# A change to a kernel

A Trainium2 kernel in Tile. Each change is traced through the code before it is run; then its result is given, and at the end why.

## The inputs

From the reference program:

~~~python
D_MODEL = 1024
BATCH = 1
SEQ = 1024
DEPTH = 1
CTX_LEN = 256
GRID_W = 64
N_HEADS = 8
QK_NOPE_DIM = 128
QK_ROPE_DIM = 64
V_HEAD_DIM = 128
Q_RANK = 384
KV_RANK = 256
ROPE_AXIS_DIM = QK_ROPE_DIM // 2
ROPE_BASE = 10000.0
Q_BLOCK = 128
S5_WIDTH = D_MODEL // 2
S5_GROUP = 16
S5_GROUPS = S5_WIDTH // S5_GROUP
S5_STATE = 64
S5_DT_MIN = 1e-3
S5_DT_MAX = 1e-1
PEER_HEADS = 8
PEER_N_KEYS = 128
PEER_EXPERTS = PEER_N_KEYS * PEER_N_KEYS
PEER_TOPK = 16
PEER_QUERY_DIM = 256
PEER_HALF = PEER_QUERY_DIM // 2
TOKEN_BLOCK = 128
IN_SPLIT_POINTS = (Q_RANK, Q_RANK + KV_RANK, Q_RANK + KV_RANK + QK_ROPE_DIM, Q_RANK + KV_RANK + QK_ROPE_DIM + S5_WIDTH, Q_RANK + KV_RANK + QK_ROPE_DIM + S5_WIDTH + D_MODEL)
IN_WIDTH = Q_RANK + KV_RANK + QK_ROPE_DIM + S5_WIDTH + 2 * D_MODEL
DEEPNORM_ALPHA = (2.0 * DEPTH) ** 0.25
DEEPNORM_BETA = (8.0 * DEPTH) ** -0.25
LN_EPS = 1e-6
N_MOD = 6
kernel_name = 'hybrid_mla_s5_peer_dit_block'
~~~

The reference program's inputs, by name, type and shape:

~~~text
x: float32 [1, 1024, 1024]
c: float32 [1, 1024]
ctx: float32 [1, 256, 1024]
c_ctx: float32 [1024]
w_mod: float32 [1, 1024, 6144]
b_mod: float32 [1, 6144]
w_in: float32 [1, 1024, 3264]
q_norm_g: float32 [1, 384]
kv_norm_g: float32 [1, 256]
w_uq: float32 [1, 384, 1536]
w_ukv: float32 [1, 256, 2048]
s5_a_re: float32 [1, 2, 32, 64]
s5_a_im: float32 [1, 2, 32, 64]
s5_log_dt: float32 [1, 2, 32]
s5_b_re: float32 [1, 2, 32, 64, 16]
s5_b_im: float32 [1, 2, 32, 64, 16]
s5_c_re: float32 [1, 2, 32, 16, 64]
s5_c_im: float32 [1, 2, 32, 16, 64]
s5_d: float32 [1, 512]
w_glu: float32 [1, 512, 2048]
w_out: float32 [1, 1024, 1024]
ln1_g: float32 [1, 1024]
ln1_b: float32 [1, 1024]
peer_wq: float32 [1, 1024, 2048]
peer_keys: float32 [1, 8, 2, 128, 128]
peer_u: float32 [1, 16384, 1024]
peer_v: float32 [1, 16384, 1024]
ln2_g: float32 [1, 1024]
ln2_b: float32 [1, 1024]
~~~

## The kernel

This version passes the check below. Parts that the changes do not touch are left out, as marked.

~~~python
import math
from contextlib import ExitStack
import concourse.bass as bass
import concourse.tile as tile
from concourse import mybir
from concourse._compat import with_exitstack
F32 = mybir.dt.float32
F32R = mybir.dt.float32r
I32 = mybir.dt.int32
U32 = mybir.dt.uint32
AF = mybir.ActivationFunctionType
ALU = mybir.AluOpType
AX = mybir.AxisListType
PSUM = bass.MemoryType.PSUM
MUL, ADD, SUB = ALU.mult, ALU.add, ALU.subtract
D = 1024
NL = 8
NT = 10
KEYS = 1280
EXPERTS = 16384
EPS = 1e-6
ALPHA = 2.0 ** 0.25
SCALE = 192.0 ** -0.5
GC1 = 0.044715
GC2 = math.sqrt(2.0 / math.pi)
# ... lines 26 to 42 stand in the diff
    nc = tc.nc
    V, S, PE, GP, SY = nc.vector, nc.scalar, nc.tensor, nc.gpsimd, nc.sync
    def dump(name, ap):
        if dbg and name in dbg:
            SY.dma_start(dbg[name], ap)
    def pool(name, bufs=1, side=None, space=None):
        kw = {"name": name, "bufs": bufs}
        if side:
            kw["side"] = side
# ... lines 52 to 57 stand in the diff
        if flip[0]:
            if scale is None:
                S.copy(o, i)
            else:
                S.activation(o, i, func=AF.Copy, scale=scale)
        elif scale is None:
            V.tensor_copy(o, i)
        else:
            V.tensor_scalar(o, i, scale, None, op0=MUL)
# ... lines 67 to 76 stand in the diff
    v_d = tc.dram_tile([8, 128, NT, 128], F32, name="v_d")
    sg_d = tc.dram_tile([NL, 128, 4, 128], F32, name="sg_d")
    mod_d = tc.dram_tile([4, D], F32, name="mod_d")
    us_d = tc.dram_tile([4, 128, 8, 192], F32, name="us_d")
    kd_d = [tc.dram_tile([240, 64], F32, name="kd_d%d" % q) for q in range(8)]
# ... lines 82 to 89 stand in the diff
        v = P.tile(n, F32, tag="rs_v" + u, name="rs_v")
        V.tensor_scalar(v, var, mul, eps, op0=MUL, op1=ADD)
        y = P.tile(n, F32, tag="rs_y" + u, name="rs_y")
        t = P.tile(n, F32, tag="rs_t" + u, name="rs_t")
        V.tensor_scalar(y.bitcast(I32), v.bitcast(I32), 1, None, op0=ALU.logical_shift_right)
        V.tensor_scalar(y.bitcast(I32), y.bitcast(I32), -1, 0x5F3759DF, op0=MUL, op1=ADD)
        for _ in range(3):
# ... lines 97 to 104 left out
    def normalize(xs, u="", P=None):
        n = len(xs)
        P = P or cols
        u += str(n) if n > 1 else ""
        mv = P.tile([128, n, 2], F32, tag="bn_a" + u, name="bn_a")
        for j, x in enumerate(xs):
            st = P.tile([128, 2, 6], F32, tag="bn_s" + u, name="bn_s")
            for i in range(2):
                V.bn_stats(st[:, i, :], x[:, i * 512:(i + 1) * 512])
            V.bn_aggr(mv[:, j, :], st)
# ... lines 115 to 119 left out
    def transpose8(x, put, tag="tp"):
        for h in range(2):
            pt = bank(tag, "tp", (128, 4, 128))
            for j in range(4):
                k = 4 * h + j
                PE.transpose(pt[:, j, :], x[:, k * 128:(k + 1) * 128], eye)
            put(h, pt)
    kpe_h = const.tile([128, KEYS], F32R, tag="kpe_h", name="kpe_h")
    kpe_l = const.tile([64, KEYS], F32R, tag="kpe_l", name="kpe_l")
    sil = const.tile([128, 8, 2], F32, tag="sil", name="sil")
    qng = const.tile([128, 3], F32, tag="qng", name="qng")
    W = pool("W")
    last = [None]
    def wload(src, shape):
# ... lines 134 to 139 left out
        flat = " ".join(names)
        v = t[:, 0:n] if len(shape) == 2 else t[:, 0:n].rearrange(f"p ({flat}) -> p {flat}", **dims)
        last[0] = SY.dma_start(v, src)
# ... lines 143 to 146 left out
    psum = pool("psum", space=PSUM)
    def bank(tag, name, shape=(128, 512)):
        return psum.tile(list(shape), F32, tag=tag, bufs={"tp": 1, "S": 3}.get(tag, 2), name=name)
    def split(hi, lo, x):
        S.copy(hi, x)
        V.tensor_tensor(lo, x, hi.bitcast(F32), op=SUB)
# ... lines 153 to 160 left out
    S.activation(sil, ccT, func=AF.Tanh, scale=0.5)
    V.scalar_tensor_tensor(sil, sil, 1.0, ccT, op0=ADD, op1=MUL)
    V.tensor_scalar(sil, sil, 0.5, None, op0=MUL)
    def c32(tag, p=None):
        return (p or s5).tile([128, 32], F32, tag=tag, name=tag)
    are, aim, ldt = c32("are"), c32("aim"), c32("ldt")
# ... lines 167 to 202 left out
    def project(n):
# ... lines 204 to 212 left out
        def put(h, pt, hm=hm, cond=cond):
# ... lines 214 to 240 left out
        V.tensor_scalar(kf, kr, 1.4426950408889634, MAGIC, op0=MUL, op1=ADD)
        V.tensor_scalar(kf, kf, MAGIC, None, op0=SUB)
        V.scalar_tensor_tensor(kr, kf, -0.693359375, kr, op0=MUL, op1=ADD)
        V.scalar_tensor_tensor(kr, kf, 2.12194440e-4, kr, op0=MUL, op1=ADD)
        V.tensor_scalar(kf, kf, 127.0, None, op0=ADD)
        V.tensor_copy(ki, kf)
        V.tensor_scalar(ki, ki, 23, None, op0=ALU.logical_shift_left)
# ... lines 248 to 251 left out
        V.tensor_tensor(o, pw2, ki.bitcast(F32), op=MUL)
    dtt, mag, ang = c32("dtt"), c32("mag"), c32("ang")
    exp_of(dtt, ldt)
    V.tensor_tensor(mag, are, dtt, op=MUL)
    exp_of(mag, mag)
    V.tensor_tensor(ang, aim, dtt, op=MUL)
    V.tensor_scalar(kf, ang, 1.0 / (2 * math.pi), MAGIC, op0=MUL, op1=ADD)
    V.tensor_scalar(kf, kf, MAGIC, None, op0=SUB)
# ... lines 260 to 263 left out
    S.activation(usn, ang, func=AF.Sin)
    S.activation(ucs, ang, func=AF.Sin, scale=0.5)
    V.tensor_tensor(ucs, ucs, ucs, op=MUL)
# ... lines 267 to 281 left out
        V.tensor_tensor(sq[0], r, r, op=MUL)
        V.tensor_tensor(sq[1], i, i, op=MUL)
        V.tensor_tensor(sq[2], r, i, op=MUL)
        V.tensor_tensor(r, sq[0], sq[1], op=SUB)
        V.tensor_tensor(i, sq[2], sq[2], op=ADD)
    for _ in range(3):
        csquare(u8r, u8i)
        V.tensor_tensor(r8, r8, r8, op=MUL)
# ... lines 290 to 318 left out
    V.tensor_tensor(den, are, are, op=MUL)
    V.tensor_tensor(t1, aim, aim, op=MUL)
    V.tensor_tensor(den, den, t1, op=ADD)
    V.reciprocal(den, den)
    V.tensor_scalar(am1, pwr[:, 1, :], -1.0, None, op0=ADD)
    V.tensor_tensor(fr, am1, are, op=MUL)
    V.tensor_tensor(t1, pwi[:, 1, :], aim, op=MUL)
    V.tensor_tensor(fr, fr, t1, op=ADD)
    V.tensor_tensor(fr, fr, den, op=MUL)
    V.tensor_tensor(fi, pwi[:, 1, :], are, op=MUL)
    V.tensor_tensor(t1, am1, aim, op=MUL)
    V.tensor_tensor(fi, fi, t1, op=SUB)
    V.tensor_tensor(fi, fi, den, op=MUL)
# ... lines 332 to 349 left out
    def s5_build(q):
# ... lines 351 to 358 left out
        V.tensor_tensor(Er, pr4, br4, op=MUL)
        V.tensor_tensor(Et, pi4, bi4, op=MUL)
        V.tensor_tensor(Er, Er, Et, op=SUB)
        V.tensor_tensor(Ei, pr4, bi4, op=MUL)
        V.tensor_tensor(Et, pi4, br4, op=MUL)
        V.tensor_tensor(Ei, Ei, Et, op=ADD)
        ks = s5.tile([128, 3, 64], F32, tag="ks", name="ks")
        for d, cols_ in ((0, ((0, 0), (64, 7))), (64, ((0, 0),))):
            rows = slice(d, d + 64)
            ps = bank("tp", "pk")
# ... lines 369 to 388 left out
        for i, E in ((0, Er), (1, Ei)):
            pp = bank("tp", "pp", (128, 4, 128))
# ... lines 391 to 400 left out
        GP.tensor_tensor(Rr, pr4, cr4, op=MUL)
        GP.tensor_tensor(Et8, pi4, cn4, op=MUL)
        GP.tensor_tensor(Rr, Rr, Et8, op=ADD)
        GP.tensor_tensor(Ri, pr4, cn4, op=MUL)
        GP.tensor_tensor(Et8, pi4, cr4, op=MUL)
        GP.tensor_tensor(Ri, Ri, Et8, op=SUB)
# ... lines 407 to 423 left out
    def s5_states(q, t):
        t["st"] = []
        for i in range(2):
            Pm = t["P"][i]
            st = s5.tile([128, 4, 160], F32, tag="st%d" % i, bufs=2, name="st")
# ... lines 429 to 436 left out
    def s5_out(q, t):
        g0 = 4 * q
        phr, phi = t["ph"]
        sr, si = t["st"]
        T, Rm = t["T"], t["R"]
# ... lines 442 to 445 left out
        gi = s5.tile([128, 4, 160], F32, tag="gi", bufs=2, name="gi")
        S.copy(dec, r8[:, g0:g0 + 4].unsqueeze(2).to_broadcast([128, 4, 160]))
        S.copy(dec[:, :, 0:1], zero4)
        V.tensor_tensor(w1t, sr, phr, op=MUL)
        V.tensor_tensor(w2t, si, phi, op=MUL)
        V.tensor_tensor(gr, w1t, w2t, op=ADD)
        V.tensor_tensor(w1t, si, phr, op=MUL)
        V.tensor_tensor(w2t, sr, phi, op=MUL)
        V.tensor_tensor(gi, w1t, w2t, op=SUB)
        f2 = "p g j -> p (g j)"
        for o, g in ((sr, gr), (si, gi)):
            V.tensor_tensor_scan(out=o.rearrange(f2), data0=dec.rearrange(f2), data1=g.rearrange(f2), initial=0.0,
                                 op0=MUL, op1=ADD)
        Hr, Hi = gr[:, :, 0:128], gi[:, :, 0:128]
        e = slice(31, 159)
# ... lines 461 to 466 left out
        pY = bank("acc", "pY", (128, 4, 8, 16))
# ... lines 468 to 471 left out
        S.copy(yv, pY.rearrange("p g l c -> p l g c"))
# ... lines 473 to 476 left out
        S.activation(z, yf, func=AF.Square)
        V.tensor_scalar(z, z, GC1, 1.0, op0=MUL, op1=ADD)
        V.tensor_tensor(z, z, yf, op=MUL)
        S.activation(z, z, func=AF.Tanh, scale=GC2)
        V.scalar_tensor_tensor(z, z, 1.0, yf, op0=ADD, op1=MUL)
        lo = 64 * (q % 2)
        for h in range(2):
            pt = bank("acc", "ptg", (128, 4, 128))
            zt = s5.tile([64, 4, 128], F32, tag="zt", bufs=1, name="zt")
            for j in range(4):
# ... lines 487 to 501 stand in the diff
    w1b = [wload(a["w_in1"][:, k:k + 4, 0:384], [128, 4, 384]) for k in (0, 4)]
    wk = [wload(a["w_ukv"][:, k, :], [128, 2048]) for k in range(2)]
    U = s5.tile([128, 32, 192], F32, tag="U", name="U")
    ul = us_d.rearrange("b (g c) l j -> l c (b g) j", c=16)
    for l in range(8):
        SY.dma_start(U[16 * l:16 * l + 16], ul[l])
    SY.dma_start(qng, a["q_norm_g"])
    kng = pre.tile([128, 2], F32, tag="kng", name="kng")
    SY.dma_start(kng, a["kv_norm_g"])
    ropt = pre.tile([128, 8, 128], F32, tag="ropt", name="ropt")
    SY.dma_start(ropt, a["rope_tok"])
    def compress(n):
# ... lines 514 to 516 left out
        SY.dma_start(hm.rearrange("p a b -> p (a b)"), hm_d[n])
        pb = bank("mm", "pb")
# ... lines 519 to 521 left out
        junk = pre.tile([128, 256], F32, tag="junk", name="junk")
        ss = cols.tile([128, 1], F32, tag="ss", name="ss")
        S.activation(junk, pb[:, 0:256], func=AF.Square, accum_out=ss)
# ... lines 525 to 527 left out
        if ctxt:
            S.copy(nrm[:, 256:320], pb[:, 256:320])
            S.copy(nrm[:, 320:384], pb[:, 256:320])
        else:
# ... lines 532 to 534 left out
            S.copy(nrm[:, 320:384], nrm[:, 256:320])
        pt = bank("S", "pt2", (128, 4, 128))
        for j in range(3):
            PE.transpose(pt[:, j, :], nrm[:, j * 128:(j + 1) * 128], eye)
        ko = n * 128
        for j in range(2):
            S.activation(ckvT[:, j, ko:ko + 128], pt[:, j, :], func=AF.Copy, scale=kng[:, j:j + 1])
        S.copy(kpe_h[:, ko:ko + 128], pt[:, 2, :])
        V.tensor_tensor(kpe_l[:, ko:ko + 128], pt[0:64, 2, :], kpe_h[0:64, ko:ko + 128].bitcast(F32), op=SUB)
    def values(n):
        for h in range(2):
            ps = bank("mm", "pv")
            for k in range(2):
                PE.matmul(ps, ckvT[:, k, n * 128:(n + 1) * 128], wk[k][:, 1024 + h * 512:1536 + h * 512],
                          start=(k == 0), stop=(k == 1))
            vt = pre.tile([128, 512], F32, tag="kv", bufs=3, name="vt")
            S.copy(vt, ps)
            S.dma_start(v_d[4 * h:4 * h + 4, :, n, :].rearrange("h p d -> p h d"), vt.rearrange("p (h d) -> p h d", h=4))
    def keys(h, c0, c1):
        ps = bank("mm", "pk")
        for k in range(2):
            PE.matmul(ps[:, 0:c1 - c0], wk[k][:, h * 128:(h + 1) * 128], ckvT[:, k, c0:c1],
                      start=(k == 0), stop=(k == 1))
        kt = pre.tile([128, 512], F32, tag="kv", bufs=3, name="kt")
        S.copy(kt[:, 0:c1 - c0], ps[:, 0:c1 - c0])
        S.dma_start(k_d[h, :, c0:c1], kt[:, 0:c1 - c0])
    for n in range(NT):
        if n < 8:
            s5_states(n, parts[n])
        if n < 7:
# ... lines 565 to 572 stand in the diff
        for c, n0, n1 in ((0, 4, 8), (1, 8, 10)):
            if n0 <= n < n1:
                for h in range(8 * (n - n0) // (n1 - n0), 8 * (n - n0 + 1) // (n1 - n0)):
                    keys(h, 512 * c, 512 * c + 512)
    values(NT - 1)
# ... lines 578 to 583 left out
    dump("sg", sg_d)
    s5.release()
    pre.release()
    def modulation_rows(M):
        rows = M.tile([128, 512], F32, tag="rows", name="rows")
        brow = M.tile([128, 512], F32, tag="brow", name="brow")
        for r in range(2):
            ps = bank("acc", "pr")
            for j in range(4):
                SY.dma_start(brow[32 * j:32 * j + 1, :], a["b_row"][r, j:j + 1, :])
            for k in range(8):
                wt = wload(a["w_mod_b"][r, k], [128, 4, 512])
                for j in range(4):
                    PE.matmul(ps[32 * j:32 * j + 1, :], sil[:, k, 0:1], wt[:, j, :],
                              start=(k == 0), stop=(k == 7), tile_position=(0, 32 * j))
                yield
            for j in range(4):
                row = 2 * r + j // 2
                sl = slice(32 * j, 32 * j + 1)
                V.scalar_tensor_tensor(rows[sl, :], ps[sl, :], 1.0 if row == 2 else 0.0, brow[sl, :],
                                       op0=ADD, op1=ADD)
                SY.dma_start(mod_d[row:row + 1, (j % 2) * 512:(j % 2) * 512 + 512], rows[sl, :])
    if stop == "pre":
        psum.release()
        W.release()
        cols.release()
        const.release()
        return
    R = {}
    def open_retrieval():
        R["pp"] = pp = pool("pp", side="right")
        R["rows"] = pool("rows", bufs=RB, side="right")
        R["diag"] = [pp.tile([128, 4, 4, 32], F32, tag="diag%d" % i, name="diag") for i in range(2)]
        for d in R["diag"]:
            V.memset(d, 0.0)
    def fin(i, P):
        t = P.tile([128, D], F32, tag="fin", name="fin")
        SY.dma_start(t, (mod_d[3], a["ln2_g"], a["ln2_b"])[i].partition_broadcast(128))
        return t
    def attention(A, grp, att):
        nt = len(grp)
        ntok = 128 * nt
# ... lines 626 to 631 left out
        for i, l in enumerate(grp):
# ... lines 633 to 643 left out
            pt = bank("tp", "ptc", (128, 4, 128))
# ... lines 645 to 649 left out
        A = pool("A")
        late = []
        def finish(P, sm3, vt, i, h):
# ... lines 653 to 656 left out
            for b0, b1 in ((0, 4), (4, 8), (8, 10)):
                pt = bank("tp", "pt", (128, 4, 128))
# ... lines 659 to 665 left out
        for pr in range(4):
# ... lines 667 to 671 left out
            for j in (2, 3, 0, 1):
                ps = bank("mm", "pq")
                for k in range(3):
                    PE.matmul(ps[:, 0:ntok], wq[:, k, j * 128:(j + 1) * 128], cqT[:, k, :], start=(k == 0), stop=(k == 2))
                if j < 2:
                    qh = A.tile([128, ntok], F32R, tag="qnh", bufs=2, name="qnh")
# ... lines 678 to 685 left out
            for hh in range(2):
                h = 2 * pr + hh
                lo = 64 * hh
                st = A.tile([128, ntok], F32R, tag="qst", bufs=2, name="qst")
# ... lines 690 to 699 left out
                vt = A.tile([128, NT, 128], F32, tag="vt", bufs=2, name="vh")
                SY.dma_start(vt, v_d[h])
                qh, ql = qn[hh]
                for i in range(nt):
# ... lines 704 to 706 left out
                    for c in range(3):
                        c0, w = 512 * c, (512 if c < 2 else 256)
                        cs = slice(c0, c0 + w)
                        ps = bank("S", "pS")[:, 0:w]
# ... lines 711 to 721 left out
                    P = A.tile([128, KEYS], F32, tag="P", bufs=2, name="P")
                    sm3 = cols.tile([128, 3], F32, tag="sm3", name="sm3")
                    for c in range(3):
                        c0, w = 512 * c, (512 if c < 2 else 256)
                        S.activation(P[:, c0:c0 + w], pS[c], func=AF.Exp, scale=SCALE, bias=mb,
                                     accum_out=sm3[:, c:c + 1])
# ... lines 728 to 736 left out
    def gates(A, grp, att):
        nt = len(grp)
        hmT, sgT = [], []
        for i, l in enumerate(grp):
            hmT.append(A.tile([128, 8, 128], F32, tag="hmT%d" % i, name="hmT"))
            SY.dma_start(hmT[i].rearrange("p a b -> p (a b)"), hm_d[l + 2])
            sgT.append(A.tile([128, 4, 128], F32, tag="sgT%d" % i, name="sgT"))
            SY.dma_start(sgT[i].rearrange("p a b -> p (a b)"), sg_d[l].rearrange("p a b -> p (a b)"))
        for j in range(4):
            cs = slice(j * 256, (j + 1) * 256)
# ... lines 747 to 765 left out
    def close(B, H, grp, mT):
        nt = len(grp)
        def table(src):
# ... lines 769 to 772 left out
        for i, l in enumerate(grp):
            xs.append(B.tile([128, D], F32, tag="x%d" % i, name="xr"))
            SY.dma_start(xs[i], a["x"][l])
        ga = table(mod_d[0])
        ws = [wload(a["w_out"][j], [128, 8, 256]) for j in range(4)]
        tabs = [ga] + [table(t) for t in (a["ln1_g"], a["ln1_b"], mod_d[2], mod_d[1])]
        h2T = []
        C = pool("C", bufs=3)
        for i, l in enumerate(grp):
            x = xs[i]
            for j in range(4):
                cs = slice(j * 256, (j + 1) * 256)
                ps = bank("mm", "po")
                for k in range(8):
                    PE.matmul(ps[:, 0:256], mT[i][:, k, :], ws[j][:, k, :], start=(k == 0), stop=(k == 7))
                t = B.tile([128, 256], F32, tag="ot", bufs=2, name="ot")
                V.tensor_tensor(t, ps[:, 0:256], tabs[0][:, cs], op=MUL)
                V.scalar_tensor_tensor(x[:, cs], x[:, cs], ALPHA, t, op0=MUL, op1=ADD)
# ... lines 791 to 794 left out
            h2T.append(H.tile([128, 8, 128], F32, tag="h2T%d" % i, name="h2T"))
# ... lines 796 to 798 left out
            if l not in DENSE:
                S.dma_start(h2_d[l], x)
            def put(h, pt, i=i):
                evac(h2T[i][:, 4 * h:4 * h + 4, :], pt)
            transpose8(x, put)
            if l in DENSE:
                S.dma_start(h2T_d[l], h2T[i].rearrange("p k t -> p (k t)"))
        C.release()
        return h2T
    def route(gi, grp, H, h2T):
        B = pool("T%d" % gi, side="right")
        nt = len(grp)
        ntok = 128 * nt
        V16 = [B.tile([128, 16, 16], F32, tag="V16_%d" % i, name="V16") for i in range(nt)]
        I16 = [B.tile([128, 16, 16], U32, tag="I16_%d" % i, name="I16") for i in range(nt)]
# ... lines 814 to 817 left out
            V.max(out=vals[:, 8:16], in_=alt)
            V.max_index(out=idx[:, 8:16], in_max=vals[:, 8:16], in_values=alt)
        TS = [B.tile([128, 8, 16], F32, tag="TS%d" % i, name="TS") for i in range(nt)]
        TP = [B.tile([128, 8, 16], U32, tag="TP%d" % i, name="TP") for i in range(nt)]
        ef = [B.tile([128, 128], F32, tag="ef%d" % i, name="ef") for i in range(nt)]
# ... lines 823 to 830 stand in the diff
            cs = slice(64 * half, 64 * half + 64)
            sif = B.tile([128, 4, 2, 16], F32, tag="sif", name="sif")
            V.tensor_copy(sif.rearrange("p h z k -> p (h z) k"), I16[i][:, 8 * half:8 * half + 8])
            pi = B.tile([128, 2, 4, 16], U32, tag="pi", name="pi")
            pf = pi.bitcast(F32)
            V.tensor_scalar(pi[:, 0], TP[i][:, hs], 4, None, op0=ALU.logical_shift_right)
# ... lines 837 to 843 stand in the diff
                    V.tensor_tensor(oh, io, pf[:, z, p].unsqueeze(3).to_broadcast(sh4), op=ALU.is_equal)
                    V.tensor_tensor(oh, oh, sif[:, p, z, :].unsqueeze(2).to_broadcast(sh4), op=MUL)
                    V.tensor_reduce(ev[:, z, p], oh, axis=AX.X, op=ADD)
            V.scalar_tensor_tensor(ef[i][:, cs], ev[:, 0].rearrange("p h k -> p (h k)"), 128.0,
                                   ev[:, 1].rearrange("p h k -> p (h k)"), op0=MUL, op1=ADD)
            g = res[grp[i]][3][:, cs]
            gv = g.rearrange("p (h k) -> p h k", k=16)
            V.tensor_tensor(gv, TS[i][:, hs], TS[i][:, hs, 0:1].to_broadcast([128, 4, 16]), op=SUB)
            S.activation(g, g, func=AF.Exp)
            gs = cols.tile([128, 4], F32, tag="gs", name="gs")
            V.tensor_reduce(gs, gv, axis=AX.X, op=ADD)
# ... lines 855 to 861 stand in the diff
            res[grp[i]][1].append(ei)
        for h in range(8):
            wq2 = wload(a["peer_wq"][h], [128, 2, 8, 128])
            kt2 = B.tile([128, 2, 128], F32, tag="keysT", bufs=2, name="keysT")
            SY.dma_start(kt2, a["keysT"][:, 2 * h:2 * h + 2, :])
            for z in range(2):
                hz = 2 * h + z
                ps = bank("mm", "pqr")
                for i in range(nt):
# ... lines 871 to 877 stand in the diff
                    PE.matmul(pz[:, 0:128], qh[:, i * 128:(i + 1) * 128], kt2[:, z, :], start=True, stop=True)
                    sc_ = B.tile([128, 128], F32, tag="sc", bufs=SCB, name="sc")
                    S.copy(sc_, pz[:, 0:128])
                    sc2 = B.tile([128, 128], F32, tag="sc2", bufs=SC2, name="sc2")
                    top16(V16[i][:, hz, :], I16[i][:, hz, :], sc_, sc2)
            for i in range(nt):
                cand = B.tile([128, 16, 16], F32, tag="cand", name="cand")
                cand2 = B.tile(sh4, F32, tag="oh", name="cand2").rearrange("p a b c -> p (a b c)")[:, 0:256]
                V.tensor_tensor(cand, V16[i][:, 2 * h, :].unsqueeze(2).to_broadcast([128, 16, 16]),
                                V16[i][:, 2 * h + 1, :].unsqueeze(1).to_broadcast([128, 16, 16]), op=ADD)
                top16(TS[i][:, h, :], TP[i][:, h, :], cand.rearrange("p a b -> p (a b)"), cand2)
# ... lines 889 to 946 stand in the diff
        hh = N.tile([128, 8, ntok], F32R, tag="hh", name="hh")
        hl = N.tile([128, 8, ntok], F32R, tag="hl", name="hl")
        for i, l in enumerate(grp):
            t = wload(h2T_d[l].rearrange("p (k t) -> p k t", k=8), [128, 8, 128])
            ts = slice(128 * i, 128 * i + 128)
            split(hh[:, :, ts], hl[:, :, ts], t)
        tags = ("acc", "acc", "S", "S", "S", "tp")
        acc = [[bank(tags[2 * i + hf], "fd") for hf in range(2)] for i in range(nt)]
        def halves(x, tag):
            hi, lo = (N.tile(list(x.shape), F32R, tag=tag + n, bufs=2, name=tag) for n in "hl")
            split(hi, lo, x)
            return hi, lo
        def values_of(b, ah, al, vh, vl):
            for i in range(nt):
                ts = slice(128 * i, 128 * i + 128)
                for hf in range(2):
                    cs = slice(512 * hf, 512 * hf + 512)
                    o = acc[i][hf]
                    PE.matmul(o, ah[:, ts], vh[:, cs], start=(b == 0), stop=False)
                    PE.matmul(o, al[:, ts], vh[:, cs], start=False, stop=False)
                    PE.matmul(o, ah[:, ts], vl[:, cs], start=False, stop=(b == EXPERTS // 128 - 1))
        late = None
# ... lines 969 to 976 stand in the diff
                ps = bank("mm", "pd")[:, 0:ntok]
                for k in range(8):
                    PE.matmul(ps, uh[:, k, :], hh[:, k, :], start=(k == 0), stop=False)
                    PE.matmul(ps, ul[:, k, :], hh[:, k, :], start=False, stop=False)
                    PE.matmul(ps, uh[:, k, :], hl[:, k, :], start=False, stop=(k == 7))
                w = N.tile([128, ntok], F32, tag="act", bufs=2, name="act")
# ... lines 983 to 989 stand in the diff
                al = N.tile([128, ntok], F32R, tag="al", bufs=2, name="al")
                split(ah, al, w)
                if late:
                    values_of(*late)
                late = 2 * p + c, ah, al, vh, vl
            yield
        values_of(*late)
        for i, l in enumerate(grp):
            settle(l, acc[i], N, "d")
    def score(l, ei):
        pp, rows = R["pp"], R["rows"]
        h2 = pp.tile([128, D], F32, tag="h2", bufs=H2B, name="h2")
        SY.dma_start(h2, h2_d[l])
        dots = pp.tile([128, 128], F32, tag="dots", bufs=2, name="dots")
        for s in range(128):
            ub = rows.tile([128, D], F32, tag="row", name="ub")
# ... lines 1006 to 1013 stand in the diff
        pp, rows, diag = R["pp"], R["rows"], R["diag"]
        z = pp.tile([128, 128], F32, tag="zz", name="zz")
        V.tensor_tensor(z, dots, dots, op=MUL)
        V.tensor_scalar(z, z, GC1, 1.0, op0=MUL, op1=ADD)
        V.tensor_tensor(z, z, dots, op=MUL)
        S.activation(z, z, func=AF.Tanh, scale=GC2)
        V.scalar_tensor_tensor(z, z, 1.0, dots, op0=ADD, op1=MUL)
        V.scalar_tensor_tensor(z, z, 0.5, g, op0=MUL, op1=MUL)
        if l in VEC:
            f = pp.tile([128, D], F32, tag="f", name="f")
            for s in range(128):
# ... lines 1025 to 1032 stand in the diff
                    V.tensor_scalar(f, vb, z[:, 0:1], None, op0=MUL)
            settle(l, f, pp)
        else:
            pt = bank("acc", "ptW")
            PE.transpose(pt[:, 0:128], z, eye)
            wT = pp.tile([128, 128], F32, tag="wT", bufs=2, name="wT")
            S.copy(wT, pt[:, 0:128])
            wq = wT.rearrange("p (q j) -> p q j", q=4)
            acc = [bank("acc", "acc") for _ in range(2)]
            for b in range(8):
# ... lines 1043 to 1045 left out
                V.memset(df[:, :, old:old + 33 * 3 + 1:33], 0.0)
                V.tensor_copy(df[:, :, new:new + 33 * 3 + 1:33], wq[:, :, new:new + 4])
                for jj in range(4):
                    for q in range(4):
                        t = 32 * q + 4 * b + jj
# ... lines 1051 to 1058 stand in the diff
            settle(l, acc, pp)
    def settle(l, acc, pp, u="f"):
        f = pp.tile([128, D], F32, tag="f", name="f") if isinstance(acc, list) else acc
        gt = fin(0, pp)
        if isinstance(acc, list):
            for hf in range(2):
                V.tensor_tensor(f[:, hf * 512:(hf + 1) * 512], acc[hf], gt[:, hf * 512:(hf + 1) * 512], op=MUL)
        else:
            V.tensor_tensor(f, f, gt, op=MUL)
        h1 = pp.tile([128, D], F32, tag="h1", name="h1")
        SY.dma_start(h1, h1_d[l])
        V.scalar_tensor_tensor(f, h1, ALPHA, f, op0=MUL, op1=ADD)
        normalize([f], u)
        V.tensor_tensor(f, f, fin(1, pp), op=MUL)
        V.tensor_tensor(f, f, fin(2, pp), op=ADD)
        SY.dma_start(out[l], f)
    def front(gi, grp, before):
        AM = pool("AM%d" % gi)
        att = [AM.tile([128, D], F32, tag="att%d" % i, name="att") for i in range(len(grp))]
        A = pool("Q")
        if gi == 0:
            M = pool("M", side="right")
        side = modulation_rows(M) if gi == 0 else iter(())
        for _ in range(TPRE[gi - 1]):
            next(before, None)
        for _ in attention(A, grp, att):
            for _ in range(2):
                next(side, None)
            for _ in range(TSTEP[gi - 1]):
                next(before, None)
        for _ in side:
            pass
        for _ in before:
            pass
        A.release()
        A = pool("G%d" % gi)
        gates(A, grp, att)
        A.release()
        if gi == 0:
            M.release()
            open_retrieval()
        H = pool("H%d" % gi, side="right")
        A = pool("MT%d" % gi)
        mT = []
        for i in range(len(grp)):
            mT.append(A.tile([128, 8, 128], F32, tag="mT%d" % i, name="mT"))
            def put(h, pt, i=i):
                evac(mT[i][:, 4 * h:4 * h + 4, :], pt, scale=0.5)
            transpose8(att[i], put)
        B = pool("B%d" % gi)
        h2T = close(B, H, grp, mT)
        B.release()
        A.release()
        AM.release()
        return route(gi, grp, H, h2T)
    res = {}
    steps = front(0, GROUPS[0], iter(()))
    with tc.high_priority(offset=PRIO[0]):
        steps = front(1, GROUPS[1], steps)
    for l in GROUPS[0]:
        retrieve(*res[l])
    with tc.high_priority(offset=PRIO[1]):
        steps = front(2, GROUPS[2], steps)
        for _ in steps:
            pass
# ... lines 1124 to 1130 stand in the diff
            pass
    N.release()
    psum.release()
    for n in ("rows", "pp"):
        R[n].release()
    W.release()
    cols.release()
    const.release()
def _rope_tables():
    import numpy as np
    t = np.arange(1024)
    inv = np.power(np.float32(10000.0), -np.arange(0, 32, 2, dtype=np.float32) / np.float32(32))
    ar = (t // 64).astype(np.float32)[:, None] * inv
    ac = (t % 64).astype(np.float32)[:, None] * inv
    cos = np.concatenate([np.cos(ar), np.cos(ar), np.cos(ac), np.cos(ac)], 1).astype(np.float32)
    sin = np.concatenate([-np.sin(ar), np.sin(ar), -np.sin(ac), np.sin(ac)], 1).astype(np.float32)
    return cos, sin
def _layout(inputs):
    import numpy as np
    g = {k: np.asarray(v) for k, v in inputs.items()}
    o = {}
    swap = np.concatenate([np.arange(16, 32), np.arange(0, 16), np.arange(48, 64), np.arange(32, 48)])
    def kblk(w, n):
        k = w.shape[0] // 128
        return w.reshape(k, 128, w.shape[1] // n, n).transpose(2, 1, 0, 3)
    o["x"] = g["x"].reshape(128, 8, 1024).transpose(1, 0, 2)
    o["ctx"] = g["ctx"].reshape(32, 8, 1024).transpose(1, 0, 2).reshape(2, 128, 1024)
    o["ccT"] = np.stack([g["c"][0], g["c_ctx"]]).reshape(2, 8, 128).transpose(2, 1, 0)
    wm = g["w_mod"][0]
    o["w_mod_a"] = wm[:, :2048].reshape(8, 128, 2048)
    o["w_mod_b"] = wm[:, 2048:].reshape(8, 128, 2, 2048).transpose(2, 0, 1, 3).reshape(2, 8, 128, 4, 512)
    o["b_col"] = g["b_mod"][0, :2048].reshape(16, 128).T
    o["b_row"] = g["b_mod"][0, 2048:].reshape(2, 4, 512)
    wi = g["w_in"][0]
    w1 = np.concatenate([wi[:, 384:640], wi[:, 640:704], wi[:, 640:704][:, swap], wi[:, 704:1216]], 1)
    o["w_in1"] = w1.reshape(8, 128, 896).transpose(1, 0, 2)
# ... lines 1167 to 1169 left out
    o["w_glu"] = kblk(g["w_glu"][0], 256).reshape(2, 4, 128, 4, 256).transpose(1, 2, 0, 3, 4)
    o["w_out"] = kblk(g["w_out"][0], 256)
    o["peer_wq"] = kblk(g["peer_wq"][0], 128).reshape(8, 2, 128, 8, 128).transpose(0, 2, 1, 3, 4)
    o["keysT"] = g["peer_keys"][0].reshape(16, 128, 128).transpose(2, 0, 1)
    o["q_norm_g"] = g["q_norm_g"][0].reshape(3, 128).T
    o["kv_norm_g"] = g["kv_norm_g"][0].reshape(2, 128).T
    uq = g["w_uq"][0].reshape(384, 4, 2, 192)
    pe = uq[:, :, :, 128:]
    uq = np.concatenate([uq[:, :, :, :128].reshape(384, 4, 256), pe.reshape(384, 4, 128),
                         pe[:, :, :, swap].reshape(384, 4, 128)], 2)
    o["w_uq"] = uq.reshape(3, 128, 4, 512).transpose(2, 1, 0, 3)
    ukv = g["w_ukv"][0].reshape(256, 8, 2, 128).transpose(0, 2, 1, 3).reshape(2, 128, 2048)
    o["w_ukv"] = ukv.transpose(1, 0, 2)
    cos, sin = _rope_tables()
    rt = np.concatenate([cos, sin], 1).reshape(128, 8, 128)
    o["rope_tok"] = rt
    rf = np.stack([cos, sin]).reshape(2, 128, 8, 64).transpose(3, 0, 2, 1).reshape(64, 2, 1024)
    o["rope_feat"] = np.concatenate([rf, rf], 0)
    for n in ("s5_a_re", "s5_a_im"):
        o[n] = g[n][0].transpose(0, 2, 1).reshape(128, 32)
    o["s5_log_dt"] = g["s5_log_dt"][0]
    for n in ("s5_b_re", "s5_b_im"):
        o[n] = g[n][0].transpose(0, 2, 1, 3).reshape(128, 32, 16)
    for n in ("s5_c_re", "s5_c_im"):
        o[n] = g[n][0].transpose(0, 3, 1, 2).reshape(128, 32, 16)
    o["s5_d"] = g["s5_d"][0].reshape(32, 16)
    for n in ("ln1_g", "ln1_b", "ln2_g", "ln2_b"):
        o[n] = g[n][0]
    o["peer_u"] = g["peer_u"][0]
# ... lines 1199 to 1207 stand in the diff
    import concourse.bacc as _bacc
    import concourse.tile as _tile
    from concourse import mybir as _mybir
    from concourse.bass_utils import run_bass_kernel_spmd as _run
    arrays = {f"in_{k}": v for k, v in _layout(inputs).items()}
    nc = _bacc.Bacc("TRN2", target_bir_lowering=False, num_devices=1)
    aps = {}
    for name, v in arrays.items():
        aps[name[3:]] = nc.dram_tensor(name, v.shape, _mybir.dt.from_np(v.dtype), kind="ExternalInput").ap()
# ... lines 1217 to 1221 left out
    return _np.ascontiguousarray(got.transpose(1, 0, 2)).reshape(1, 1024, 1024)
~~~

## The check

Each version is built for the chip and then run in the instruction-level simulator with its race detector on. The run must end, and the outputs must be finite and agree with the reference within bounds. A version can fail by a data race, a semaphore race, a deadlock, NaN or inf, wrong values, a read of memory that it has not written, or a refusal by the build. The simulator fills memory that was never written with NaN and refuses most reads of bytes that still belong to an earlier tile. Tile gives a tile its slot at its first write; tiles of one tag take their slots in the order in which the code first writes them, while other ready work may be reordered; a deadlock over slots is found when the kernel is built. The race detector takes semaphore waits and drains, with what follows from them, as order. Queue order serves between TensorE's matmuls and transposes, except in the row-tile case below; on another engine it does not order a compute instruction's write after an earlier compute instruction's read, whatever the distance. It also counts as data races, when nothing orders them, two engines on one PSUM bank and 32-partition quadrant, reads included; two matmuls from different row tiles of one tiling mode into one bank and quadrant; and two Pool instructions in which different Q7 cores both read or both write the same 16 partitions, the cores being counted from each operand's start partition. A wait on an engine's compute instruction covers its earlier compute instructions. Most reads of SBUF or PSUM bytes last written under another tensor's name are refused, padding included.

## Change 1, to the kernel above

~~~diff
--- before.py
+++ after.py
@@ -26,17 +26,23 @@
 MAGIC = 12582912.0
 WBUFS = 4
 NRES = 4
+NEI = 3
 RB = 7
 SCB = 2
 SC2 = 1
 H2B = 1
 HMB = 3
-GROUPS = ((0, 1), (2, 3, 4), (5, 6, 7))
+GROUPS = ((0, 1, 2), (3, 4, 5), (6, 7))
 DENSE = (3, 4, 5)
 VEC = (6, 7)
 TSTEP = (4, 2)
 TPRE = (0, 0)
-RATIO = (1, 1)
+CHUNK = 32
+GTP = 2
+STB = 1
+FIRST = 0
+EB = 3
+EBANK = "S"
 PRIO = (0, 1500, 0)
 @with_exitstack
 def block_kernel(ctx: ExitStack, tc: tile.TileContext, a: dict, out: bass.AP, dbg=None, stop=None):
@@ -52,6 +58,7 @@
         if space is not None:
             kw["space"] = space
         return tc.alloc_tile_pool(**kw)
+    FI = (GP if FIRST else V).tensor_scalar
     flip = [0]
     def evac(o, i, scale=None):
         flip[0] ^= 1
@@ -67,10 +74,8 @@
     const = pool("const")
     eye = const.tile([128, 128], F32, tag="eye", name="eye")
     SY.dma_start(eye, a["eye"])
-    iota16 = const.tile([128, 16], F32, tag="iota16", name="iota16")
-    SY.dma_start(iota16, a["iota16"])
-    tok = const.tile([128, 1], F32, tag="tok", name="tok")
-    SY.dma_start(tok, a["tok"])
+    iota = const.tile([128, 128], F32, tag="iota", name="iota")
+    SY.dma_start(iota, a["iota"])
     cols = pool("cols", bufs=4)
     hm_d = tc.dram_tile([NT, 128, 8 * 128], F32, name="hm_d")
     k_d = tc.dram_tile([8, 128, KEYS], F32, name="k_d")
@@ -82,8 +87,7 @@
     h1_d = tc.dram_tile([NL, 128, D], F32, name="h1_d")
     h2_d = tc.dram_tile([NL, 128, D], F32, name="h2_d")
     h2T_d = tc.dram_tile([NL, 128, D], F32, name="h2T_d")
-    DTOK = 128 * len(DENSE)
-    gT_d = tc.dram_tile([EXPERTS + 128, DTOK], F32, name="gT_d")
+    gT_d = tc.dram_tile([128 * len(DENSE) // CHUNK, 128, 128, CHUNK], F32, name="gT_d")
     def rstd_of(var, eps, mul=1.0, u="", P=None):
         n = list(var.shape)
         P = P or cols
@@ -487,15 +491,7 @@
                 l = 4 * h + j
                 PE.transpose(pt[0:64, j, :], z[:, l * 64:(l + 1) * 64], eye)
             S.activation(zt, pt[0:64], func=AF.Copy, scale=0.5)
-            last[0] = S.dma_start(sg_d[4 * h:4 * h + 4, lo:lo + 64, q // 2, :].rearrange("l p c -> p l c"), zt)
-    zeros = const.tile([128, 128], F32, tag="zeros", name="zeros")
-    V.memset(zeros, 0.0)
-    blank = gT_d[0:EXPERTS].rearrange("e t -> (e t)").rearrange("(c p r) -> c p r", p=128, r=D).rearrange(
-        "c p (a b) -> c p a b", b=128)
-    def clear(n):
-        m = EXPERTS * DTOK // (128 * D)
-        for c in range(n * m // 8, (n + 1) * m // 8):
-            S.dma_start(blank[c], zeros.unsqueeze(1).to_broadcast([128, D // 128, 128]))
+            S.dma_start(sg_d[4 * h:4 * h + 4, lo:lo + 64, q // 2, :].rearrange("l p c -> p l c"), zt)
     zero4 = s5.tile([128, 4, 1], F32, tag="zero4", name="zero4")
     GP.memset(zero4, 0.0)
     parts = [s5_build(0)]
@@ -565,8 +561,6 @@
             parts.append(s5_build(n + 1))
         if 0 < n < 9:
             s5_out(n - 1, parts[n - 1])
-            with tc.issue_after(last[0].ins):
-                clear(n - 1)
         compress(n)
         if n:
             values(n - 1)
@@ -823,8 +817,6 @@
         for l in grp:
             res[l] = [l, [], None, (B.tile([128, 128], F32, tag="g%d" % l, name="g") if l in DENSE else
                                R["pp"].tile([128, 128], F32, tag="g", bufs=NRES, name="g"))]
-        put = [[R["pp"].tile([128, 128], dt, tag=n, bufs=len(DENSE), name=n) for dt, n in ((F32, "ad"), (I32, "ix"))]
-               if l in DENSE else None for l in grp]
         sh4 = [128, 2, 16, 16]
         def choose(i, half):
             hs = slice(4 * half, 4 * half + 4)
@@ -837,7 +829,7 @@
             V.tensor_scalar(pi[:, 1], TP[i][:, hs], 15, None, op0=ALU.bitwise_and)
             V.tensor_copy(pf, pi)
             ev = pf
-            io = iota16.unsqueeze(1).unsqueeze(1).to_broadcast(sh4)
+            io = iota[:, 0:16].unsqueeze(1).unsqueeze(1).to_broadcast(sh4)
             for z in range(2):
                 for p in (slice(0, 2), slice(2, 4)):
                     oh = B.tile(sh4, F32, tag="oh", name="oh")
@@ -855,7 +847,6 @@
             V.reciprocal(gs, gs)
             V.tensor_tensor(gv, gv, gs.unsqueeze(2).to_broadcast([128, 4, 16]), op=MUL)
             if grp[i] in DENSE:
-                spread(B, DENSE.index(grp[i]), half, ef[i], res[grp[i]][3], *put[i])
                 return
             ei = R["pp"].tile([128, 64], I32, tag="ei%d" % half, bufs=NRES, name="ei")
             V.tensor_copy(ei, ef[i][:, cs])
@@ -871,7 +862,7 @@
                     for k in range(8):
                         PE.matmul(ps[:, i * 128:(i + 1) * 128], wq2[:, z, k, :], h2T[i][:, k, :],
                                   start=(k == 0), stop=(k == 7))
-                qh = B.tile([128, ntok], F32, tag="qh", bufs=1 if gi == 1 else 2, name="qh")
+                qh = B.tile([128, ntok], F32, tag="qh", bufs=1 if nt == 3 else 2, name="qh")
                 S.copy(qh, ps[:, 0:ntok])
                 for i in range(nt):
                     pz = bank("mm", "pz")
@@ -889,58 +880,48 @@
             if h % 4 == 3:
                 for i in range(nt):
                     choose(i, h // 4)
-                if h == 3 and any(put):
-                    waiting.append(parting)
             yield
+        places = []
         for i, l in enumerate(grp):
-            if l not in VEC + DENSE:
-                pt = bank("tp", "ptE", (128, 4, 128))
-                PE.transpose(pt[:, 0, :], ef[i], eye)
-                eiT = R["pp"].tile([128, 128], I32, tag="eiT", bufs=2, name="eiT")
-                V.tensor_copy(eiT, pt[:, 0, :])
+            if l in VEC:
+                continue
+            pt = bank("tp", "ptE", (128, 4, 128))
+            PE.transpose(pt[:, 0, :], ef[i], eye)
+            eiT = R["pp"].tile([128, 128], I32, tag="pli" if l in DENSE else "eiT", bufs=1 if l in DENSE else NEI, name="eiT")
+            V.tensor_copy(eiT, pt[:, 0, :])
+            if l in DENSE:
+                PE.transpose(pt[:, 1, :], res[l][3], eye)
+                pl = R["pp"].tile([128, 3, 128], F32, tag="pl", bufs=3, name="pl")
+                S.mul(pl[:, 2], pt[:, 1, :], 0.5)
+                V.tensor_scalar(pl[:, 1].bitcast(I32), eiT, 7, None, op0=ALU.logical_shift_right)
+                V.tensor_copy(pl[:, 0], pl[:, 1].bitcast(I32))
+                V.tensor_scalar(eiT, eiT, 127, None, op0=ALU.bitwise_and)
+                V.tensor_copy(pl[:, 1], eiT)
+                places.append((DENSE.index(l), pl))
+            else:
                 res[l][2] = eiT
         B.release()
         H.release()
-    puts = []
-    def parting():
-        part = cols.tile([1, 1], F32, tag="part", name="part")
-        SY.dma_start(part, gT_d[0:1, 0:1])
-    def spread(B, i, half, ef, g, ad, ix):
-        two = B.tile([128, 2, 16, 16], F32, tag="oh", name="two").rearrange("p a b c -> p (a b c)")
-        wr, junk = two[:, 0:128], two[:, 128:256]
-        n = 64 * half + 64
-        cs = slice(n - 64, n)
-        V.tensor_copy(wr[:, 0:n], g[:, 0:n])
-        for h in range(4 * half, 4 * half + 4):
-            own = slice(16 * h, 16 * h + 16)
-            V.memset(wr[:, own], 0.0)
-            for s in range(16 * h, 16 * h + 16):
-                V.scalar_tensor_tensor(junk[:, 0:n], ef[:, 0:n], ef[:, s:s + 1], wr[:, 0:n], op0=ALU.is_equal, op1=MUL,
-                                       accum_out=ad[:, s:s + 1])
-            V.memset(wr[:, own], 1024.0)
-        place, spare, av = wr[:, cs], junk[:, cs], ad[:, cs]
-        V.tensor_scalar(place, av, 512.0, None, op0=ALU.is_gt)
-        V.tensor_tensor(av, av, g[:, cs], op=ADD)
-        V.tensor_scalar(av, av, 0.5, None, op0=MUL)
-        SY.dma_start(spare, a["spare"][:, cs])
-        V.tensor_scalar(spare, spare, float(EXPERTS * DTOK + (16384 - 128) * i), None, op0=ADD)
-        V.scalar_tensor_tensor(spare, ef[:, cs], float(-DTOK), spare, op0=MUL, op1=ADD)
-        V.tensor_tensor(spare, spare, place, op=MUL)
-        V.scalar_tensor_tensor(place, ef[:, cs], float(DTOK), spare, op0=MUL, op1=ADD)
-        V.tensor_scalar(ix[:, cs], place, tok, float(128 * i), op0=ADD, op1=ADD)
-        flat = gT_d.rearrange("e (t o) -> (e t) o", o=1)
-        def one(s):
-            st = GP.indirect_dma_start(out=flat, out_offset=bass.IndirectOffsetOnAxis(ap=ix[:, s:s + 1], axis=0),
-                                       in_=ad[:, s:s + 1], in_offset=None)
-            for x in puts:
-                tc.declare_no_dep(st.ins, x.ins, reason="other places, or the other half, which a read of the table parts")
-            puts.append(st)
-        for s in range(n - 64, n):
-            waiting.append(lambda s=s: one(s))
-    waiting = []
-    def proceed(n):
-        for _ in range(min(n, len(waiting))):
-            waiting.pop(0)()
+        if places:
+            E = pool("E%d" % gi, side="right")
+            for i, pl in places:
+                for c in range(128 // CHUNK):
+                    spread(E, i, c, pl)
+                    yield
+            E.release()
+    def spread(E, i, c, pl):
+        stage = E.tile([128, 128, CHUNK], F32, tag="stage", bufs=STB, name="stage")
+        for q in range(0, CHUNK, 4):
+            ps = bank(EBANK, "pe", (128, 4, 128))
+            for k in range(4):
+                t = c * CHUNK + q + k
+                first = E.tile([128, 128], F32, tag="first", bufs=EB, name="first")
+                second = E.tile([128, 128], F32, tag="second", bufs=EB, name="second")
+                FI(first, iota, pl[:, 0, t:t + 1], None, op0=ALU.is_equal)
+                V.tensor_scalar(second, iota, pl[:, 1, t:t + 1], pl[:, 2, t:t + 1], op0=ALU.is_equal, op1=MUL)
+                PE.matmul(ps[:, k, :], second, first, start=True, stop=True)
+            S.copy(stage[:, :, q:q + 4].rearrange("p i t -> p t i"), ps)
+        SY.dma_start(gT_d[i * (128 // CHUNK) + c], stage)
     def dense(N, grp):
         nt = len(grp)
         ntok = 128 * nt
@@ -969,8 +950,9 @@
         for p in range(EXPERTS // 256):
             ut = wload(a["peer_uT"][p], [128, 2, 8, 128])
             vt = wload(a["peer_v"][256 * p:256 * p + 256].rearrange("(c p) d -> p c d", c=2), [128, 2, D])
-            gt = N.tile([128, 2, ntok], F32, tag="gt", bufs=2, name="gt")
-            SY.dma_start(gt, gT_d[256 * p:256 * p + 256].rearrange("(c p) t -> p c t", c=2))
+            if p % GTP == 0:
+                gt = N.tile([128, ntok // CHUNK, 2 * GTP, CHUNK], F32, tag="gt", bufs=2, name="gt")
+                SY.dma_start(gt, gT_d[:, :, 2 * p:2 * p + 2 * GTP, :].rearrange("c j i t -> j c i t"))
             for c in range(2):
                 uh, ul = halves(ut[:, c], "u")
                 vh, vl = halves(vt[:, c], "v")
@@ -983,7 +965,8 @@
                 xg = N.tile([128, ntok], F32, tag="xg", bufs=2, name="xg")
                 S.activation(w, ps, func=AF.Square, scale=math.sqrt(GC1))
                 V.scalar_tensor_tensor(w, w, 1.0, ps, op0=ADD, op1=MUL)
-                V.tensor_tensor(xg, ps, gt[:, c, :], op=MUL)
+                V.tensor_tensor(xg.rearrange("p (c t) -> p c t", t=CHUNK), ps.rearrange("p (c t) -> p c t", t=CHUNK),
+                                gt[:, :, 2 * (p % GTP) + c, :], op=MUL)
                 S.activation(w, w, func=AF.Tanh, scale=GC2)
                 V.scalar_tensor_tensor(w, w, 1.0, xg, op0=ADD, op1=MUL)
                 ah = N.tile([128, ntok], F32R, tag="ah", bufs=2, name="ah")
@@ -1006,8 +989,6 @@
             GP.indirect_dma_start(out=ub, out_offset=None, in_=a["peer_u"],
                                   in_offset=bass.IndirectOffsetOnAxis(ap=ei[s // 64][:, s % 64:s % 64 + 1], axis=0))
             V.scalar_tensor_tensor(ub, ub, 1.0, h2, op0=MUL, op1=MUL, accum_out=dots[:, s:s + 1])
-            if s % RATIO[0] == 0:
-                proceed(RATIO[1])
         return dots
     def retrieve(l, ei, eiT, g):
         dots = score(l, ei)
@@ -1025,8 +1006,6 @@
                 vb = rows.tile([128, D], F32, tag="row", name="vb")
                 GP.indirect_dma_start(out=vb, out_offset=None, in_=a["peer_v"],
                                       in_offset=bass.IndirectOffsetOnAxis(ap=ei[s // 64][:, s % 64:s % 64 + 1], axis=0))
-                if s % RATIO[0] == 0:
-                    proceed(RATIO[1])
                 if s:
                     V.scalar_tensor_tensor(f, vb, z[:, s:s + 1], f, op0=MUL, op1=ADD)
                 else:
@@ -1051,8 +1030,6 @@
                         vb = rows.tile([128, D], F32, tag="row", name="vb")
                         GP.indirect_dma_start(out=vb, out_offset=None, in_=a["peer_v"],
                                               in_offset=bass.IndirectOffsetOnAxis(ap=eiT[:, t:t + 1], axis=0))
-                        if (t + b) % RATIO[0] == 0:
-                            proceed(RATIO[1])
                         for hf in range(2):
                             PE.matmul(acc[hf][32 * q:32 * q + 32, :], dg[:, q, jj, :], vb[:, hf * 512:(hf + 1) * 512],
                                       start=(b == 0 and jj == 0), stop=(b == 7 and jj == 3), tile_position=(0, 32 * q))
@@ -1124,7 +1101,6 @@
     for l in range(2, NL):
         if l not in DENSE:
             retrieve(*res[l])
-    proceed(len(waiting))
     N = pool("N")
     with tc.high_priority(offset=PRIO[2]):
         for _ in dense(N, DENSE):
@@ -1199,9 +1175,7 @@
     o["peer_v"] = g["peer_v"][0]
     o["peer_uT"] = g["peer_u"][0].reshape(64, 2, 128, 8, 128).transpose(0, 4, 1, 3, 2)
     o["eye"] = np.eye(128, dtype=np.float32)
-    o["tok"] = np.arange(128, dtype=np.float32).reshape(128, 1)
-    o["spare"] = 128 * np.tile(np.arange(128, dtype=np.float32), (128, 1))
-    o["iota16"] = np.tile(np.arange(16, dtype=np.float32), (128, 1))
+    o["iota"] = np.tile(np.arange(128, dtype=np.float32), (128, 1))
     return {k: np.ascontiguousarray(v) for k, v in o.items()}
 def kernel(**inputs):
     import numpy as _np
~~~

### Trace

**Step 1. Hunks.**
- Constants: adds `NEI`, `CHUNK=32`, `GTP=2`, `STB=1`, `FIRST=0`, `EB=3` and `EBANK="S"`. `GROUPS` becomes (0,1,2),(3,4,5),(6,7) and `RATIO` goes.
- `FI` is an alias of `V.tensor_scalar`.
- const: `iota16`, `tok` and `zeros` go; `iota` [128,128] arrives.
- `gT_d` becomes [12,128,128,32]. The zero fill (`clear`, `issue_after`) goes.
- `route`: `put` and the scatter go. New pp tags are `pli` (1) and `pl` (3), `eiT` gets `bufs=NEI`, and the new right-side pool `E1` has `stage`, `first` and `second`.
- `spread` is rewritten with matmuls into tag "S".
- `dense`: `gt` is [128,12,4,32], loaded every second `p`.
- `score`, `retrieve` and the tail: `proceed` goes.
- `_layout`: `tok`, `spare` and `iota16` go; `iota` arrives.

**Step 2. Are removed names still used?** The printed uses of `waiting`, `proceed`, `puts`, `parting`, `RATIO`, `DTOK`, `zeros`, `tok` and `iota16` are all in removed lines. `last[0]` is still written by `wload`, and its printed reader under `issue_after` is gone. `FI` follows `V, S, PE, GP, SY = ...`, so `V` exists. Left-out lines might name one of these; nothing printed shows it.

**Step 3. Does the regrouping break the tail loop?** `for l in GROUPS[0]: retrieve(*res[l])` now runs 0, 1, 2. The unchanged tail is `for l in range(2, NL): if l not in DENSE: retrieve(*res[l])`, which runs 2, 6, 7. Token block 2 is therefore retrieved twice. Are its inputs still alive the second time?
- `g`, `ei0` and `ei1` have 4 slots, and their tiles come in the order 0, 1, 2, 6, 7. Tile 7 needs one freed slot; 0 and 1 end with their single retrieval, issued earlier. Tile 2 is held until its last reader.
- `eiT` has 3 slots for 0, 1, 2, with no reuse.
- `h2_d[2]`, `h1_d[2]` and `mod_d` are not rewritten. `z` reads `g` and does not write it.

The second run therefore computes the same numbers. Deadlock over `g`? Tile 7 waits on `retrieve(0)`, whose code precedes `front(2)`, so there is no cycle.

Do two DMAs to `out[2]` race? `SY.dma_start(out[l], f)` reads `f`, tag "f" in pp with one buffer. The second settle's first write to a new `f` needs the earlier tile's release, which depends on that DMA finishing. The second DMA reads this new `f`. That chain orders the two writes. The cost is only time.

The `diag` pair is cleared at `old` and filled at `new` for each `b`. The line that sets `old` is left out, but several retrievals in sequence already ran through it.

**Step 4. Generators and pool order.** `route` yields, so `T0` opens at the first `next` within `front(1)`, above H0, pp and rows. For group 1, `B.release()` and `H.release()` precede `pool("E1", side="right")`. In `front(2)`, `for _ in before: pass` ends E1 before H2 opens, so the right side stays a stack. Group 2 is all VEC, so `places` is empty and no E2 is opened.

**Step 5. Preparing `pl`.** `ef[i]` is [token, slot], and its transpose gives [slot, token]. `eiT` receives exact integers. `pl[:,1]` as I32 takes id>>7, `pl[:,0]` takes its float, `eiT` is masked by 127, and `pl[:,1]` is overwritten with the float of the low part. The read of `pl[:,1]` as I32 precedes its overwrite, and Tile orders these accesses on one tile. `pl[:,2]` = 0.5·g from the second transpose.

Both transposes share one "tp" bank with V and S readers. Do those collide? Tile serializes two engines on a bank of one tensor, which covers V reading column block 0 before the second transpose. `pli` has one slot, and its last use for l=3 precedes the first write for l=4. `pl` has 3 slots for 3 tiles. `res[l][3]` is a tile of `B`, used before `B.release()`, and both halves are filled by `choose` before its early return.

**Step 6. `spread` by hand.** For i=0, c=0, q=0, k=0, t is 0. `first[s,i]` = (i == hi) and `second[s,j]` = (j == lo)·0.5g. The matmul gives out[j,i] = Σ_s second[s,j]·first[s,i], the summed weight of expert 128i+j; duplicate experts add, as they should. The middle trip c=2, q=16, k=1 has t=81. The last, c=3, q=28, k=3, has t=127.

Four matmuls with `start=True` go into one bank. The Trainium skill's PSUM page says `first_mm` clears the bits over the bank and not the data; none of these accumulates afterwards, and their columns are disjoint. The bank is 4·128·4 = 2048 bytes.

`S.copy` writes `stage[:, :, q:q+4]`. q=0..28 covers all 32 tokens, so the DMA reads no unwritten bytes. `stage` has one slot, so the next chunk's first copy waits for the DMA. Both pointer scalars are F32, and every operand starts at partition 0. `iota` is loaded from the new `_layout` entry.

**Step 7. Tag "S" against attention.** "S" has three banks. Attention writes three `pS` tiles and drains them by `Exp`, as the printed lines show; the yield position is left out. Spread's tiles each free after one copy and depend on nothing in attention. No hold-and-wait forms.

**Step 8. `gT_d` coverage and `dense`.** Chunks i·4+c for i=0..2 and c=0..3 fill all 12, so the removed zero fill is not needed. At p=0, `gt` loads i=0..3. At p=1 it is reused with index 2+c, i.e. i=2p+c; at p=62 it loads 124..127, and p=63 reads 126 and 127. Expert 256p+128c+j matches `peer_v`'s "(c p) d". Token 128i+32c+t matches `hh`'s columns. The slice gt[:, :, idx, :] is [128,12,32], equal to `ps` split by 32. The factor 0.5 is present once. DRAM order comes from the tracked tile `gT_d`, whose reads follow the writes in code.

**Step 9. Space.** For `dense`: N is 24576 (hh, hl) + 32768 (u, v halves) + 12288 (act, xg, ah, al) + 12288 (gt) + 12288 (fin, f, h1) = 94208. W is 32768, printed const about 11360, rows 28672 and pp about 33792. The sum is about 200800 of about 212,800, leaving some 12 KB for `cols`, whose tiles are small.

In `front(1)`, nt=3 beside a three-block T0 resembles the old `front(2)` beside T1. pp grows 2560 bytes (pl, pli, one eiT, less ad and ix), while T0 loses two `g` tiles of 512 each. Net growth is about 1.5 KB. The Q pool's total is partly left out, so this cannot be closed in bytes. E1 (16384+3072) is smaller than the H1+T1 it replaces.

**Step 10. Forecast.** The widest suspicion was the double retrieval of block 2. It repeats the same result, and the single "f" slot orders its output. The riskiest new access is the read of `gT_d` in `dense`, closed by the 12 full `SY.dma_start(gT_d[...], stage)` writes. The residual risk is the unprinted space in `front(1)`. The expectation is that the version passes.

Verdict before the run: it passes the check (chance of passing: 80 in 100).

### Result

The version passed the check.

## Why change 1 passed

A near version deadlocked:

~~~text
DeadlockException: Deadlock detected!
Tile vh_18090 (needed by I-18091, InstDMACopy from kernel.py::695) is waiting for a slot of tag 'vt' of pool 'A' (bufs=2); all of that tag's slots are held by vh_17020, vh_17557.
Tile pt_17593 (needed by I-17594, InstMatmult from kernel.py::654) is waiting for a slot of tag 'tp' of pool 'psum' (bufs=1); all of that tag's slots are held by ptE_17168.
Tile pl_17173 (needed by I-17174, InstActivation from kernel.py::895) is waiting for a slot of tag 'pl' (without tag= or offset=, a tile's tag is its name) of pool 'pp' (bufs=2); all of that tag's slots are held by pl_17151, pl_17162.
[cut]
~~~

From that version to this one:

~~~diff
--- before.py
+++ after.py
@@ -863,5 +863,5 @@
                         PE.matmul(ps[:, i * 128:(i + 1) * 128], wq2[:, z, k, :], h2T[i][:, k, :],
                                   start=(k == 0), stop=(k == 7))
-                qh = B.tile([128, ntok], F32, tag="qh", bufs=1 if gi == 1 else 2, name="qh")
+                qh = B.tile([128, ntok], F32, tag="qh", bufs=1 if nt == 3 else 2, name="qh")
                 S.copy(qh, ps[:, 0:ntok])
                 for i in range(nt):
@@ -892,5 +892,5 @@
             if l in DENSE:
                 PE.transpose(pt[:, 1, :], res[l][3], eye)
-                pl = R["pp"].tile([128, 3, 128], F32, tag="pl", bufs=2, name="pl")
+                pl = R["pp"].tile([128, 3, 128], F32, tag="pl", bufs=3, name="pl")
                 S.mul(pl[:, 2], pt[:, 1, :], 0.5)
                 V.tensor_scalar(pl[:, 1].bitcast(I32), eiT, 7, None, op0=ALU.logical_shift_right)
~~~

The place that could most easily have broken is the `places` loop in `route`. It builds the `pl` tile of every dense block (3, 4, 5) before the first `spread` call, and only `spread` reads these tiles after their preparation. All three are therefore alive together, and `bufs=3` on tag "pl" gives each its own slot.

The near version had `bufs=2`. Its message says that `pl_17173`, needed by an InstActivation, waits while `pl_17151` and `pl_17162` hold both slots. That activation is `S.mul(pl[:, 2], pt[:, 1, :], 0.5)`. While it waits, its source `ptE_17168` keeps the only "tp" bank, so `pt_17593`, likely the `pt` of `finish` in attention, waits too, and `vh_18090` waits behind held `vt` slots.

What kept `spread` from freeing the first two tiles lies in the cut part of the message. Likely it is the three "S" banks shared with attention, which stalls on "tp". With three slots the `S.mul` and the copies run, `ptE` is freed and attention goes on.

The message shows the deciding rule at work: a later tile of a tag waits while earlier ones hold all its slots. A tile gives up its slot only after its last access. The `qh` edit appears in no printed line of the message.

On a chip. No chip run of this version is shown, and a pass in the simulator leaves that open.

The trace in hindsight. The forecast was right. Step 5 decided it: "`pl` has 3 slots for 3 tiles". It did not say why all three must live at once, nor that the one "tp" bank couples `route` to attention. Step 7 tested only tag "S", although the near message runs through "tp", and it rested on the left-out yield position of attention. Steps 2 and 3 also leaned on left-out lines. Step 7's words that the tiles of `spread` "depend on nothing in attention" hold for data but not for slots: `pl` is filled from `ptE`, whose one "tp" bank attention uses too. The numbers hold: recounted, `pp` is 33792 bytes, N is 94208, the `pp` growth is 2560, and the `gt` indices at p = 0, 1, 62 and 63 are right. The result settles the space doubt in `front(1)`, the second retrieval of block 2, and the left-out uses of removed names.

To carry over. When a change prepares one tile per block in a loop and reads them only in a later loop, count how many are alive at once against `bufs`. Then see which shared PSUM bank stays held if the last of them has to wait.
